# A change to a kernel

A Trainium2 kernel in Tile. Each change is traced through the code before it is run; then its result is given, and at the end why.

## The inputs

From the reference program:

~~~python
D_MODEL = 1024
BATCH = 1
SEQ = 512
DEPTH = 1
CTX_LEN = 256
GRID_W = 64
HY_WIDTH = 512
HY_BANDS = 16
HY_EMB = 2 * HY_BANDS + 1
HY_FILTER_ORDER = 64
HY_DECAY_TARGET = 1e-2
HY_DECAY_SHORT = 0.3
HY_DECAY_LONG = 1.5
RW_HEADS = 8
RW_HEAD = 64
RW_WIDTH = RW_HEADS * RW_HEAD
LORA_W = 64
LORA_A = 64
LORA_G = 128
RW_LN_EPS = 64e-5
SCAN_DIRECTIONS = (False, True)
HY_COLS = 3 * HY_WIDTH
RW_COLS = 3 * RW_WIDTH + LORA_W + LORA_A + LORA_G
GATE_COLS = 2 * D_MODEL
IN_COLS = HY_COLS + RW_COLS + GATE_COLS
RW_SPLITS = (RW_WIDTH, 2 * RW_WIDTH, 3 * RW_WIDTH, 3 * RW_WIDTH + LORA_W, 3 * RW_WIDTH + LORA_W + LORA_A)
STATE_LO = RW_WIDTH
STATE_HI = 3 * RW_WIDTH + LORA_W + LORA_A
N_EXPERTS = 16
D_EXPERT = 2048
EC_CAPACITY = 2
NORM_EPS = 1e-6
kernel_name = 'hyena_rwkv7_ec_moe_diffusion_block'
~~~

The reference program's inputs, by name, type and shape:

~~~text
x: float32 [1, 512, 1024]
c: float32 [1, 1024]
ctx: float32 [1, 256, 1024]
c_ctx: float32 [1024]
mod_w: float32 [1, 1024, 6144]
mod_b: float32 [1, 6144]
norm1_pre: float32 [1, 1024]
norm1_post: float32 [1, 1024]
norm2_pre: float32 [1, 1024]
norm2_post: float32 [1, 1024]
w_in: float32 [1, 1024, 5376]
hy_conv_w: float32 [1, 3, 1536]
hy_conv_b: float32 [1, 1536]
hy_ffn_w1: float32 [1, 33, 64]
hy_ffn_b1: float32 [1, 64]
hy_ffn_w2: float32 [1, 64, 64]
hy_ffn_b2: float32 [1, 64]
hy_ffn_w3: float32 [1, 64, 1024]
hy_freq: float32 [1, 64]
hy_bias: float32 [1, 512]
hy_proj: float32 [1, 512, 1024]
rw_mu: float32 [1, 2, 1792]
rw_w0: float32 [1, 2, 512]
rw_w_up: float32 [1, 2, 64, 512]
rw_a0: float32 [1, 2, 512]
rw_a_up: float32 [1, 2, 64, 512]
rw_g_up: float32 [1, 128, 512]
rw_k_k: float32 [1, 512]
rw_k_a: float32 [1, 512]
rw_r_k: float32 [1, 8, 64]
rw_ln_g: float32 [1, 512]
rw_ln_b: float32 [1, 512]
rw_proj: float32 [1, 512, 1024]
w_out: float32 [1, 1024, 1024]
router_w: float32 [1, 1024, 16]
exp_w1: float32 [1, 16, 1024, 2048]
exp_w3: float32 [1, 16, 1024, 2048]
exp_w2: float32 [1, 16, 2048, 1024]
~~~

## The kernel

This version passes the check below. Parts that the changes do not touch are left out, as marked.

~~~python
import math
from contextlib import ExitStack
import numpy as np
import concourse.bass as bass
import concourse.tile as tile
from concourse import mybir
F32 = mybir.dt.float32
F32R = mybir.dt.float32r
BF16 = mybir.dt.bfloat16
AF = mybir.ActivationFunctionType
ALU = mybir.AluOpType
AX = mybir.AxisListType
PSUM = bass.MemoryType.PSUM
P = 128
D = 1024
T = 512
CT = 256
S = T + CT
HYW = 512
HY = 1536
RW = 1792
NE = 16
CAP = 64
DF = 2048
KD = D // P
C = 64
NCH = S // C
NCC = CT // C
BASE = 16
NM0 = 4
NST = 1
# ... lines 32 to 35 left out
PJO = ((1, 0), (0, 1))
HPB = 300
NPW = 256
NRAW = 2
NW3 = 2
NGT = 3
EWS = ((0,), (0,), (0,))
NMW, NW2, NWH = 2, 5, 3
FW = 72 + 64 + 2 * HYW
# ... lines 45 to 52 stand in the diff
ROWSPLIT = 12
def row_places():
    at, place, t = 0, {}, 0
    for n, (name, k) in enumerate(ROWS):
        if n == ROWSPLIT:
            t, at = 1, 0
        place[name] = (t, at, k)
        at += k
    return place
PLACE = row_places()
def tables():
# ... lines 64 to 71 left out
    gt, ge = s[:, None] > t[None, :], s[:, None] >= t[None, :]
# ... lines 73 to 89 left out
    at, where, parts = 0, {}, []
# ... lines 91 to 95 left out
    tt = np.concatenate([np.arange(0, T, 2), np.arange(1, T, 2)])
# ... lines 97 to 115 left out
def laid_out(inputs):
    a = {n: np.asarray(v) for n, v in inputs.items()}
    out = {n: np.ascontiguousarray(a[n]) for n in _PLAIN}
    cols = np.zeros((2, P, P), np.float32)
    for name, (t, at, k) in PLACE.items():
        cols[t, at:at + k] = a[name].reshape(k, P)
    out["cols"] = np.ascontiguousarray(cols.transpose(2, 0, 1))
    fw = np.zeros((64, FW), np.float32)
    fw[:33, 0:64] = a["hy_ffn_w1"][0]
    for q, name in enumerate(("hy_freq", "hy_ffn_b1", "hy_ffn_b2")):
# ... lines 126 to 131 left out
    lay = lambda v, shape, order: np.ascontiguousarray(v.reshape(shape).transpose(order))
    out["w_in"] = lay(a["w_in"], (KD, P, -1, P), (2, 1, 0, 3))
    out["mod_w"] = lay(a["mod_w"], (2, 4, P, 24, 256), (3, 0, 2, 1, 4))
    for n in ("exp_w1", "exp_w3"):
# ... lines 136 to 148 stand in the diff
            return A.activation(out, in_, func, scale=scale, **kw)
        return A.activation(out, in_, func, bias=bias, scale=scale, **kw)
    def tt(e, out, a, b, op):
        e.tensor_tensor(out, a, b, op=op)
    def stt(out, a, s, b, op0, op1):
        V.scalar_tensor_tensor(out, a, s, b, op0=op0, op1=op1)
    def ts(e, out, a, s1, s2=None, op0=ALU.mult, op1=None):
        kw = {} if op1 is None else {"op1": op1}
        e.tensor_scalar(out, a, s1, s2, op0=op0, **kw)
    def parts(hi, lo, raw, e=V):
        act(hi, raw, AF.Copy)
        tt(e, lo, raw, hi, ALU.subtract)
    cp = ctx.enter_context(tc.tile_pool(name="const", bufs=1))
    raws = ctx.enter_context(tc.tile_pool(name="raw", bufs=NRAW))
    zl = cp.tile([P, P], BF16, name="zl")
    V.memset(zl, 0.0)
    def raw_tile(name):
        return raws.tile([P, 1024], F32, tag="raw", name=name)
# ... lines 167 to 173 left out
    cols = cp.tile([P, 2, P], F32, name="cols")
# ... lines 175 to 182 left out
    g_d = tc.dram_tile([16, P, T], F32, name="g_d")
    h_d = tc.dram_tile([4, P, KD, T // 4], F32, name="h_d")
# ... lines 185 to 189 left out
    w_in = I["w_in"]
    with ExitStack() as t1:
        ps = t1.enter_context(tc.tile_pool(name="ps", bufs=1, space=PSUM))
        def bank(tag, bufs, name):
            return ps.tile([P, 512], F32, tag=tag, bufs=bufs, name=name)
        def pmm(name):
            return bank("mm", 1, name)
        def pfl(name):
            return bank("fl", 1, name)
# ... lines 199 to 209 left out
        tp = tw.enter_context(tc.tile_pool(name="t1", bufs=1))
# ... lines 211 to 228 left out
        def taps(dst, pt, n, before, centre, after, bias=0.0):
# ... lines 230 to 237 left out
        sc = tp.tile([P, KD, 32], F32, name="sc")
        sg = tp.tile([P, T], F32, name="sg")
# ... lines 240 to 297 left out
        p1 = t1.enter_context(ExitStack())
# ... lines 299 to 423 left out
        with ExitStack() as e3:
            hp = e3.enter_context(tc.tile_pool(name="hy", bufs=1))
# ... lines 426 to 445 left out
                    kh = hp.tile([P, 4, P], F32, tag="t_", bufs=1, name=f"kh{i}{q}")
# ... lines 447 to 551 left out
            for f in range(4):
# ... lines 553 to 558 left out
                t_ = hp.tile([P, 2, HYW], F32, tag="t_", name=f"t_{f}")
# ... lines 560 to 565 left out
            for g in range(4):
# ... lines 567 to 573 left out
                act(yo, po[:, 0:256], AF.Copy)
# ... lines 575 to 578 left out
                act(z, z, AF.Copy, scale=col("hy_bias", g))
                stt(yy, yy, hinv[:, g:g + 1], z, ALU.mult, ALU.add)
                tt(V, yy, yy, u[:, g, :], ALU.mult)
                SY.dma_start(out=u_d[g], in_=yy)
# ... lines 583 to 614 stand in the diff
                SY.dma_start(out=x_d.rearrange("m a s t -> (m a s t)").rearrange("(p f) -> p f", p=P), in_=zx[:, 0:f])
            xfs = [rp.tile([P, 2, 2, 4, C], F32, name=f"xf{i}") for i in range(2)]
            for xf in xfs:
                G.memset(xf, 0.0)
            def blocks(dram, first, n, width=C):
                return bass.AP(dram.tensor, dram.offset + first * (width + 1) * width,
# ... lines 621 to 655 stand in the diff
                ap = ap.rearrange("p (a c t) -> p a c t", a=2, t=C)
# ... lines 657 to 692 stand in the diff
                    tt(G, flat(w1), flat(gs), flat(w1), ALU.subtract)
                    tt(G, F[:, 0:3, gi, 0], g3[:, 0:3, C - 1], gm[:, 1:4], ALU.add)
                    tt(G, F[:, 0:3, gi, 1], g3[:, 6:3:-1, C - 1], gm[:, 7:4:-1], ALU.add)
                    act(F[:, 0:3, gi, :], F[:, 0:3, gi, :], AF.Exp, scale=DECAY)
                    act(F[:, 3, gi, 0:1], g3[:, 3, C - 1:C], AF.Exp, scale=DECAY)
                    act(F[:, 3, gi, 1:2], gm[:, 4:5], AF.Exp, scale=DECAY)
                    if bt:
                        act(FE[:, gi, 0:1], gm[:, 0:1], AF.Exp, scale=DECAY)
                        act(FE[:, gi, 1:2], g3[:, 7, C - 1:C], AF.Exp, scale=DECAY)
                    b_ = bs[g].rearrange("p (a t) -> p a t", a=2)
                    if bt == 1:
# ... lines 704 to 723 stand in the diff
                        act(flat(ax), flat(ta), AF.Identity, bias=al, scale=be)
# ... lines 725 to 755 stand in the diff
                            tt(V, M[h][:, gi, d], pss[h][:, 4 * C * d:4 * C * d + 4 * C].rearrange("p (j t) -> p j t", t=C),
                               mask.rearrange("p (j t) -> p j t", j=1).to_broadcast([P, 4, C]), ALU.mult)
# ... lines 758 to 772 stand in the diff
                V.tensor_copy(rt_[F_], nb[F_])
                at = lambda t, o, *dims: bass.AP(t.tensor, t.offset + o, [[t.ap[0][0], 2 * n], *map(list, dims)])
                G.memset(rb, 0.0)
                G.memset(at(rb, 0, [BASE + 1, BASE]), 1.0)
                def contract(out_, sizes, x, y):
# ... lines 778 to 801 stand in the diff
                jx = lambda a, j: 3 - j if a else j
                for gi in range(2):
                    for a in range(2):
                        for h in range(2):
                            m0 = 2 * gi + h
                            src = bass.AP(x_d.tensor, x_d.offset + (2 * (m0 + a * 15 * 4) + a) * 33 * 32,
                                          [[32, 32], [(1 - 2 * a) * 8 * 33 * 32, 16], [1, 32]])
                            SY.dma_start(out=XX[R[h][a], gi].rearrange("p q j t -> p (q j) t"), in_=src)
                def each(fn):
                    for gi in range(2):
                        for j in range(4):
                            for h in range(2):
                                for a in range(2):
# ... lines 815 to 843 stand in the diff
                            r = R[h][a]
                            src = XX[r, gi, 1:3, ::-1] if a else XX[r, gi, 2:0:-1]
                            if h:
                                G.tensor_copy(XF[r, gi, :, :, FC[a]], src)
                            else:
                                act(XF[r, gi, :, :, FC[a]], src, AF.Copy)
# ... lines 850 to 856 stand in the diff
                        if h:
                            V.tensor_copy(XF[r, :, a, :, FC[1 - a]], p3(pz)[r])
                        else:
# ... lines 860 to 923 stand in the diff
                            tt(V, flat4(st), flat4(four(p3)), by4(F[:, j]), ALU.mult)
# ... lines 925 to 940 stand in the diff
                        y_ = bass.AP(y_.tensor, y_.offset + c0 * C, [[y_.ap[0][0], P], [T, 2], [(c1 - c0) * C, 2], [1, C]])
                        if bt == 1:
# ... lines 943 to 1020 stand in the diff
        tw.close()
    w2p = ctx.enter_context(tc.tile_pool(name="w2p", bufs=NW2, side="right"))
    slots, chunks = [w2p], [0]
    def wchunk(name):
# ... lines 1025 to 1027 left out
    t2 = ctx.enter_context(ExitStack())
    ps = t2.enter_context(tc.tile_pool(name="ps2", bufs=1, space=PSUM))
    def bank(tag, bufs, name):
        return ps.tile([P, 512], F32, tag=tag, bufs=bufs, name=name)
# ... lines 1032 to 1037 left out
    mp = t2.enter_context(tc.tile_pool(name="moe", bufs=1))
    xn = mp.tile([P, 4, D], F32, name="xn")
    sm = mp.tile([P, 4, 8], F32, name="sm")
    rt = mp.tile([P, KD, NE], F32, name="rt")
    x1_d = tc.dram_tile([4, P, D], F32, name="x1_d")
    EW = [[(V, G)[i] for i in x] for x in EWS]
    def halves(w, k, name, es):
        src = w.rearrange("(k p) f -> p k f", p=P)
# ... lines 1046 to 1048 left out
        for i in range(0, k, n):
            raw = raw_tile(f"w_{name}{i}").rearrange("p (k f) -> p k f", k=n)
# ... lines 1051 to 1059 left out
    with ExitStack() as e4:
# ... lines 1061 to 1064 left out
        with ExitStack() as e3:
            pj = e3.enter_context(tc.tile_pool(name="pj", bufs=1))
# ... lines 1067 to 1087 left out
                    gt = pj.tile([P, T], F32, tag="gt", bufs=NGT, name=f"gg{i}{q}")
# ... lines 1089 to 1101 left out
        V.tensor_reduce(out=rts, in_=rtm[:, 1].rearrange("p k e -> p e k"), axis=AX.X, op=ALU.add)
        all1 = op.tile([P, P], F32, name="all1")
        G.memset(all1, 1.0)
        pt = bank("tr", 2, "prt")
# ... lines 1106 to 1142 left out
    mp = t2.enter_context(tc.tile_pool(name="moe2", bufs=1))
# ... lines 1144 to 1151 left out
    V.tensor_reduce(out=sx[:, :, 0], in_=lg, axis=AX.X, op=ALU.max)
    tt(V, lg, lg, bc(sx[:, :, 0:1]), ALU.subtract)
    act(lg, lg, AF.Exp)
    V.tensor_reduce(out=sx[:, :, 1], in_=lg, axis=AX.X, op=ALU.add)
    V.reciprocal(sx[:, :, 2], sx[:, :, 1])
    tt(V, lg, lg, bc(sx[:, :, 2:3]), ALU.mult)
    pt = bank("tr", 2, "pta")
# ... lines 1159 to 1163 left out
    src = affT
    for r in range(CAP // 8):
        V.max(out=m8, in_=src)
        V.match_replace(out=work[r % 2], in_to_replace=m8, in_values=src, imm_value=-1.0)
        src = work[r % 2]
    sel = work[(CAP // 8) % 2]
    one = mp.tile([NE, T], F32, tag="ye", bufs=2, name="one")
    G.memset(one, 1.0)
    ts(V, sel, src, 0.0, None, ALU.is_lt)
    V.tensor_tensor_scan(posm, one, sel, 0.0, op0=ALU.mult, op1=ALU.add)
# ... lines 1174 to 1176 left out
    pt = bank("tr", 2, "ptp")
# ... lines 1178 to 1200 left out
        pb = bank("tr", 2, f"pbp{q}")
        mm(pb, sel, affT, start=True, stop=True)
        gb = mp.tile([P, T], F32, tag="gb", name=f"gb{q}")
        act(gb, pb, AF.Copy)
        pb = bank("tr", 2, f"pbq{q}")
        mm(pb, sel, posm, start=True, stop=True)
# ... lines 1207 to 1266 left out
        s_ = sm[:, n, :]
# ... lines 1268 to 1272 left out
        SY.dma_start(out=out[0, n * P:(n + 1) * P, :], in_=fo[n])
# ... lines 1274 to 1279 left out
    arrays, I = {}, {}
# ... lines 1281 to 1289 left out
~~~

## The check

Each version is built for the chip and then run in the instruction-level simulator with its race detector on. The run must end, and the outputs must be finite and agree with the reference within bounds. A version can fail by a data race, a semaphore race, a deadlock, NaN or inf, wrong values, a read of memory that it has not written, or a refusal by the build. The simulator fills memory that was never written with NaN and refuses most reads of bytes that still belong to an earlier tile. Tile gives a tile its slot at its first write; tiles of one tag take their slots in the order in which the code first writes them, while other ready work may be reordered; a deadlock over slots is found when the kernel is built.

## Change 1, to the kernel above

~~~diff
--- before.py
+++ after.py
@@ -45,8 +45,9 @@
 DECAY = -math.exp(-0.5) / 2.0
 EPS = 1e-6
 EPS_LN = 64e-5
-GRP, HOP = 0.65, 1.45
 NMS, NAR, NBK, NUV, NBT = (3, 2), 3, 1, 2, 2
+WORDS = {"k3": 3 * T}
+TWO = {}
 ROWS = [("c", 8), ("c_ctx", 8), ("norm1_pre", 8), ("rw_mu", 28), ("rw_w0", 8), ("rw_a0", 8), ("rw_k_k", 4),
         ("rw_k_a", 4), ("rw_r_k", 4), ("rw_ln_g", 4), ("rw_ln_b", 4), ("hy_bias", 4), ("norm2_pre", 8),
         ("hy_conv_w", 36), ("hy_conv_b", 12), ("mod_b", 48)]
@@ -136,13 +137,147 @@
         out[n] = lay(a[n], (NE, KD, P, 4, 512), (0, 3, 2, 1, 4))
     out["exp_w2"] = lay(a["exp_w2"], (NE, 4, 4, P, D), (0, 1, 3, 2, 4))
     return out
+class Plan:
+    def __init__(self, nc):
+        self.on, self.ops, self.open, self.nc = False, [], None, nc
+        self.last = {}
+    def engine(self, name):
+        real, plan = getattr(self.nc, name), self
+        class Proxy:
+            def __getattr__(self, what):
+                f = getattr(real, what)
+                if not plan.on:
+                    return f
+                return lambda *a, **k: plan.add(name, what, f, a, k)
+        return Proxy()
+    def cut(self):
+        self.open = None
+    @staticmethod
+    def region(ap):
+        lo, hi = 0, 0
+        for s, n in list(ap.ap)[1:]:
+            lo, hi = lo + min(0, s * (n - 1)), hi + max(0, s * (n - 1))
+        if str(ap.space).endswith(bass.MemoryType.DRAM):
+            return ap.tensor.name, 0, 1, 0, 1 << 40, True
+        w, n = ap.ap[0]
+        p, f = ap.offset // w, ap.offset % w
+        return ap.tensor.name, p, p + n, f + lo, f + hi + 1, False
+    def add(self, engine, what, f, a, k):
+        aps = [x for x in list(a) + list(k.values()) if isinstance(x, bass.AP) and hasattr(x.tensor, "name")]
+        out = k.get("out", a[0] if a else None)
+        outs = [out] + ([k["accum_out"]] if "accum_out" in k else [])
+        reads = [self.region(x) for x in aps if not any(x is o for o in outs)]
+        writes = [self.region(x) for x in outs]
+        if engine == "tensor":
+            writes = [(w[0], w[1], w[2], 0, 1 << 30, False) for w in writes]
+        n = lambda x: math.prod(m for _, m in list(x.ap)[1:])
+        size = n(k["in_"]) if what == "tensor_reduce" else n(out)
+        call = (f, a, k)
+        if engine == "tensor":
+            lhs = a[1]
+            rows, cols = lhs.ap[0][1], n(lhs)
+            single = lhs.dtype == F32R or what == "transpose"
+            t = 0.22 if what == "transpose" else 0.045 if rows <= 32 else 0.058 if min(rows, cols) <= 64 and not single else (
+                size * (0.00055 if single else 0.00175) + 0.02)
+            if self.open is not None:
+                o = self.open
+                o["calls"].append(call)
+                o["cost"] += t
+                o["reads"] += reads
+                o["writes"] += writes
+                return None
+            self.open = dict(e=engine, calls=[call], cost=0.15 + t, lat=0.35, reads=reads, writes=writes)
+            self.ops.append(self.open)
+            return None
+        self.open = None
+        if what == "dma_start":
+            src = k["in_"]
+            run = list(src.ap)[-1][1] * 4 if list(src.ap)[-1][0] == 1 else 4
+            size = math.prod(m for _, m in src.ap) * 4
+            cost, lat = 0.07, 2.2 + size / (180e3 if run >= 512 else 60e3)
+        elif engine == "gpsimd":
+            cost, lat = 0.1 + 0.0023 * size, 0.1
+        elif engine == "scalar":
+            cost, lat = 0.15 + 0.0009 * size, 0.15
+        else:
+            cost, lat = 0.07 + (0.0021 if what == "tensor_tensor_scan" else 0.00103) * size, 0.13
+        self.ops.append(dict(e=engine, calls=[call], cost=cost, lat=lat, reads=reads, writes=writes))
+        return None
+    def run(self, tc):
+        self.on, self.open = False, None
+        ops, seen = self.ops, {}
+        hit = lambda x, y: x[1] < y[2] and y[1] < x[2] and x[3] < y[4] and y[3] < x[4]
+        for i, o in enumerate(ops):
+            o["i"], o["pred"], o["succ"] = i, {}, []
+            def after(j, full):
+                if j != i:
+                    o["pred"][j] = o["pred"].get(j, False) or full
+            for r in o["reads"]:
+                for j, w in seen.setdefault(r[0], ([], []))[0]:
+                    if hit(r, w):
+                        after(j, True)
+            for w in o["writes"]:
+                ws, rs = seen.setdefault(w[0], ([], []))
+                for j, x in rs:
+                    if hit(w, x):
+                        after(j, True)
+                if not w[5]:
+                    for j, x in ws:
+                        if hit(w, x):
+                            after(j, True)
+                inside = lambda x: w[1] <= x[1] and x[2] <= w[2] and w[3] <= x[3] and x[4] <= w[4] and not w[5]
+                ws[:] = [x for x in ws if not inside(x[1])]
+                rs[:] = [x for x in rs if not inside(x[1])]
+            for w in o["writes"]:
+                seen[w[0]][0].append((i, w))
+            for r in o["reads"]:
+                seen[r[0]][1].append((i, r))
+            for j in o["pred"]:
+                ops[j]["succ"].append(i)
+        for o in reversed(ops):
+            o["rank"] = o["cost"] + max((o["lat"] + ops[j]["rank"] for j in o["succ"]), default=0.0)
+        left = [len(o["pred"]) for o in ops]
+        ready = {}
+        for o in ops:
+            o["from"] = 0.0
+            if not o["pred"]:
+                ready.setdefault(o["e"], []).append(o)
+        free, order = {}, []
+        while any(ready.values()):
+            best = None
+            for e, rs in ready.items():
+                if rs:
+                    t = free.get(e, 0.0)
+                    o = min(rs, key=lambda o: (max(t, o["from"]), -o["rank"]))
+                    s = max(t, o["from"])
+                    if best is None or s < best[0]:
+                        best = (s, o)
+            s, o = best
+            ready[o["e"]].remove(o)
+            free[o["e"]] = s + o["cost"]
+            order.append(o)
+            for j in o["succ"]:
+                p = ops[j]
+                p["from"] = max(p["from"], s + o["cost"] + o["lat"])
+                left[j] -= 1
+                if not left[j]:
+                    ready.setdefault(p["e"], []).append(p)
+        self.span = max(free.values())
+        with tc.manual_schedule():
+            for o in order:
+                for f, a, k in o["calls"]:
+                    f(*a, **k)
+        self.ops = []
 def program(nc, tc, I, out, dbg=None):
     ctx = ExitStack()
-    V, G, A, TE, SY = nc.vector, nc.gpsimd, nc.scalar, nc.tensor, nc.sync
+    plan = Plan(nc)
+    V, G, A, TE, SY = (plan.engine(e) for e in ("vector", "gpsimd", "scalar", "tensor", "sync"))
+    cut = plan.cut
     def dump(name, ap):
         if dbg and name in dbg:
             SY.dma_start(out=dbg[name], in_=ap)
-    mm = TE.matmul
+    def mm(*a, **k):
+        return TE.matmul(*a, **k)
     def act(out, in_, func, bias=0.0, scale=1.0, accum=None):
         kw = {} if accum is None else {"accum_out": accum}
         if func == AF.Copy:
@@ -583,32 +718,33 @@
                 if dbg and "yhy" in dbg:
                     SY.dma_start(out=dbg["yhy"][:, g, :], in_=yy)
         p1.close()
-        def gates(i, q, h):
-            pt = pfl(f"pgate{q}{i}")
-            for n in range(4):
-                o = HY + RW + ((i + n) % 2) * D + ((i + n) // 2) * P
-                w = raw_tile(f"w_gate{q}{i + n}").rearrange("p (k f) -> p k f", k=KD)
-                SY.dma_start(out=w, in_=w_in[o // P])
-                for k in range(KD):
-                    mm(pt[:, P * n:P * n + P], w[:, k, :], h[:, k, :], start=k == 0, stop=k == KD - 1)
-                    if k % 4 == 3:
-                        yield 0.9, 0.0
-            t_ = fp.tile([P, T], F32, tag="stg", bufs=NST, name=f"gt{q}{i}")
-            act(t_, pt, AF.Tanh, scale=0.5)
-            SY.dma_start(out=g_d[i:i + 4, :, q * P:q * P + P].rearrange("n p t -> p n t"),
-                         in_=t_.rearrange("p (n t) -> p n t", n=4))
         we.close()
         with ExitStack() as e2:
-            fp = e2.enter_context(tc.tile_pool(name="fp", bufs=1, side="right"))
-            rq = e2.enter_context(tc.tile_pool(name="rq", bufs=1))
             rp = e2.enter_context(tc.tile_pool(name="rw", bufs=1))
             fwd_seq = list(range(NCH))
             bwd_seq = list(range(NCC - 1, -1, -1)) + list(range(NCH - 1, NCC - 1, -1))
             seqs = (fwd_seq, bwd_seq)
             HR = (slice(0, 64), slice(64, 128))
+            rings = {}
+            def turns(key, make, n):
+                r = rings.setdefault(key, [[], 0])
+                if len(r[0]) < n:
+                    r[0].append(make(f"{key}_{len(r[0])}"))
+                r[1] += 1
+                return r[0][(r[1] - 1) % n]
+            def buf(key, shape, n=1):
+                size = math.prod(shape[1:])
+                t = turns(key, lambda name: rp.tile([P, WORDS.get(key, size)], F32, name=name), TWO.get(key, n))[:, 0:size]
+                if len(shape) == 2:
+                    return t
+                d = "abcdef"[:len(shape) - 1]
+                return t.rearrange(f"p ({' '.join(d)}) -> p {' '.join(d)}", **dict(zip(d[1:], shape[2:])))
+            sbank = lambda key, n, name: turns("ps" + key, lambda name: bank(key, n, name), n)
+            smm = lambda name: sbank("mm", 1, name)
+            sfl = lambda name: sbank("fl", 1, name)
             N_d = [tc.dram_tile([32, C + 1, C], F32, name=f"N_d{n}") for n in range(2)]
             X_d = [tc.dram_tile([64, 2, 33, 32], F32, name=f"X_d{n}") for n in range(2)]
-            zx = rq.tile([P, 3 * T], F32, tag="k3", name="zx")
+            zx = buf("k3", [P, 3 * T])
             G.memset(zx, 0.0)
             for x_d in X_d:
                 f = x_d.shape[0] * 2 * 33 * 32 // P
@@ -621,35 +757,31 @@
                                [[BASE * (width + 1), n * width // BASE], [width, BASE], [1, BASE]])
             us = []
             for g in range(4):
-                ur = rq.tile([P, 2, 2, P], F32, tag="gs", name=f"ur{g}")
+                ur = buf("gs", [P, 2, 2, P])
                 A.dma_start(out=ur, in_=I["ups"][g])
                 u_ = rp.tile([P, 2, 2, P], F32R, name=f"us{g}")
                 act(u_, ur, AF.Copy)
                 for i in range(2):
                     tt(G, u_[HR[1 - i], i], ur[HR[1 - i], i], u_[HR[1 - i], i], ALU.subtract)
                 us.append(u_)
+            def gates(i, q, h):
+                pt = sfl(f"pgate{q}{i}")
+                for n in range(4):
+                    o = HY + RW + ((i + n) % 2) * D + ((i + n) // 2) * P
+                    w = turns("raw", raw_tile, NRAW).rearrange("p (k f) -> p k f", k=KD)
+                    SY.dma_start(out=w, in_=w_in[o // P])
+                    for k in range(KD):
+                        mm(pt[:, P * n:P * n + P], w[:, k, :], h[:, k, :], start=k == 0, stop=k == KD - 1)
+                        if k % 4 == 3:
+                            cut()
+                t_ = buf("stg", [P, T], NST)
+                act(t_, pt, AF.Tanh, scale=0.5)
+                SY.dma_start(out=g_d[i:i + 4, :, q * P:q * P + P].rearrange("n p t -> p n t"),
+                             in_=t_.rearrange("p (n t) -> p n t", n=4))
             bs = [rp.tile([P, T], F32, name=f"bs{g}") for g in range(4)]
             Y = [rp.tile([P, 2, T], F32, name=f"Y{i}") for i in range(2)]
             state = [None, None]
-            done, filled, levelled = set(), set(), set()
-            clock = [0.0]
-            def weave(streams):
-                at, wait, todo = [0.0] * len(streams), [None] * len(streams), list(range(len(streams)))
-                while todo:
-                    free = [i for i in todo if wait[i] is None or wait[i]()]
-                    i = next((i for i in free if at[i] <= clock[0]), None)
-                    if i is None:
-                        clock[0] = min(at[i] for i in free)
-                        continue
-                    wait[i] = None
-                    r = next(streams[i], False)
-                    if r is False:
-                        todo.remove(i)
-                    elif callable(r):
-                        wait[i] = r
-                    else:
-                        clock[0] += r[0]
-                        at[i] = clock[0] + r[1]
+            plan.on = True
             def both(ap, bt):
                 if bt == 0:
                     return ap.rearrange("p (a c t) -> p a c t", a=1, t=C).to_broadcast([P, 2, 4, C])
@@ -657,36 +789,36 @@
                 return ap if bt == 1 else ap[:, ::-1]
             def pieces(u):
                 sg, bt, nm = u["sg"], u["bt"], u["nm"]
-                W = 2 * C if bt else C
-                AR = u["AR"] = rp.tile([P, 2, 2, 4, W], F32, tag="AR", bufs=NAR, name=f"AR{nm}")
-                BK = u["BK"] = rp.tile([P, 2, 2, 4, 2, C], F32, tag="BK", bufs=NBK, name=f"BK{nm}")
-                F = u["F"] = rp.tile([P, 4, 2, 2], F32, tag="F", bufs=3, name=f"F{nm}")
-                FE = u["FE"] = rp.tile([P, 2, 2], F32, tag="FE", bufs=3, name=f"FE{nm}")
+                AA = u["AA"] = buf("AA", [P, 2, 2, 4, C], NAR)
+                AR = u["AR"] = buf("AR", [P, 2, 2, 4, C], NAR) if bt else None
+                BK = u["BK"] = buf("BK", [P, 2, 2, 4, 2, C], NBK)
+                F = u["F"] = buf("F", [P, 4, 2, 2], 3)
+                FE = u["FE"] = buf("FE", [P, 2, 2], 3)
                 n = T if bt else CT
                 b4 = lambda t: t.rearrange("p a (c t) -> p a c t", t=C)
                 for gi in range(2):
                     g = 2 * sg + gi
                     e = f"{nm}{gi}"
-                    k3 = rq.tile([P, 3, n], F32, tag="k3", name=f"k3{e}")
+                    k3 = buf("k3", [P, 3, n])
                     SY.dma_start(out=k3, in_=k3_d[g][:, :, CT:] if bt else k3_d[g][:, :, 0:CT])
-                    w1 = rq.tile([P, 2, CT], F32, tag="w1", name=f"w1{e}")
-                    ta = rq.tile([P, 2, CT], F32, tag="ta", name=f"ta{e}")
+                    w1 = buf("w1", [P, 2, CT])
+                    ta = buf("ta", [P, 2, CT])
                     for d in range(2):
                         part = 0 if bt == 0 else 1 + ((bt == 2) != (d == 1))
                         sl = slice(CT * part, CT * (part + 1))
-                        pus = pmm(f"pus{e}{d}")
+                        pus = smm(f"pus{e}{d}")
                         for i, dst in enumerate((w1, ta)):
                             pu = pus[:, CT * i:CT * (i + 1)]
                             mm(pu, us[g][:, i, d, :], lh[:, i, sl], start=True, stop=False)
                             mm(pu, us[g][HR[i], i, d, :], ll[HR[i], sl], start=False, stop=True)
                             b0 = 14 + 8 * i + 4 * d + g
                             act(dst[:, d], pu, AF.Tanh, bias=par[:, b0:b0 + 1], scale=0.5)
-                        yield 0.7, 2.0
+                        cut()
                     flat = lambda t: t.rearrange("p a t -> p (a t)")
                     ts(V, flat(w1), flat(w1), 1.0, None, ALU.add)
-                    gs = rq.tile([P, 2, CT], F32, tag="gs", name=f"gs{e}")
+                    gs = buf("gs", [P, 2, CT])
                     V.tensor_tensor_scan(flat(gs), K("cmask"), flat(w1), 0.0, op0=ALU.mult, op1=ALU.add)
-                    gm = rq.tile([P, 8], F32, tag="gm", bufs=2, name=f"gm{e}")
+                    gm = buf("gm", [P, 8], 2)
                     g3 = flat(gs).rearrange("p (c t) -> p c t", t=C)
                     V.tensor_copy(gm, g3[:, :, 31])
                     tt(V, g3, g3, gm.rearrange("p (c a) -> p c a", a=1).to_broadcast([P, 8, C]), ALU.subtract)
@@ -704,20 +836,20 @@
                         ts(V, b_, ta, par[:, 46 + g:47 + g], par[:, 50 + g:51 + g], ALU.mult, ALU.add)
                     elif bt == 2:
                         stt(b_[:, ::-1], ta, par[:, 46 + g:47 + g], b_[:, ::-1], ALU.mult, ALU.add)
-                    E1 = rq.tile([P, 2, CT], F32, tag="E1", name=f"E1{e}")
-                    E3 = rq.tile([P, 2, CT], F32, tag="E3", name=f"E3{e}")
+                    E1 = buf("E1", [P, 2, CT])
+                    E3 = buf("E3", [P, 2, CT])
                     xs_ = ((w1, gs, DECAY), (gs, w1, -DECAY))
                     for d, (x1, x2, sgn) in enumerate(xs_):
                         act(E1[:, d], x1[:, d], AF.Exp, scale=sgn)
                         act(E3[:, d], x2[:, d], AF.Exp, scale=-sgn)
-                    tt(V, AR[:, gi, :, :, 0:C], both(k3[:, 0], bt), b4(E1), ALU.mult)
+                    tt(V, AA[:, gi], both(k3[:, 0], bt), b4(E1), ALU.mult)
                     if bt:
-                        rz = rq.tile([P, T], F32, tag="rz", name=f"rz{e}")
+                        rz = buf("rz", [P, T])
                         SY.dma_start(out=rz, in_=cz_d[g][:, CT:])
-                        E2 = rq.tile([P, 2, CT], F32, tag="E1", name=f"E2{e}")
+                        E2 = buf("E1", [P, 2, CT])
                         for d, (x1, x2, sgn) in enumerate(xs_):
                             act(E2[:, d], x2[:, d], AF.Exp, scale=sgn)
-                        tt(G, AR[:, gi, :, :, C:], both(rz, bt), b4(E2), ALU.mult)
+                        tt(G, AR[:, gi], both(rz, bt), b4(E2), ALU.mult)
                     for s_ in range(2):
                         ax = gs if s_ == 0 else ta
                         be, al = par[:, 30 + 8 * s_ + g:31 + 8 * s_ + g], par[:, 34 + 8 * s_ + g:35 + 8 * s_ + g]
@@ -725,31 +857,31 @@
                         tt(V, flat(ax), flat(ax), flat(E3), ALU.mult)
                         tt(G if s_ else V, BK[:, gi, :, :, s_, :], b4(ax), both(k3[:, 1 + s_], bt), ALU.mult)
                     if bt == 2:
-                        kr = rq.tile([P, T], F32, tag="E3", name=f"kr{g}")
-                        vz = rq.tile([P, T], F32, tag="w1", name=f"vz{g}")
+                        kr = buf("E3", [P, T])
+                        vz = buf("w1", [P, T])
                         SY.dma_start(out=vz, in_=cz_d[8 + g][:, CT:])
                         for r, n3 in ((HR[0], 2), (HR[1], 1)):
                             tt(G, kr[r], k3[r, n3], rz[r], ALU.mult)
                         tt(V, bs[g], bs[g], kr, ALU.mult)
-                        pb = pmm(f"pbs{g}")
+                        pb = smm(f"pbs{g}")
                         mm(pb, K("bones"), bs[g], start=True, stop=True)
                         tt(V, bs[g], pb, vz, ALU.mult)
-                        yield 0.9, 0.0
+                        cut()
             at = lambda d, j: 3 - j if d else j
             def scores(u, part):
-                nm, AR, BK = u["nm"], u["AR"], u["BK"]
-                M = [rp.tile([P, 2, 2, 4, C], F32, tag=f"M{h}{part}", bufs=NMS[part], name=f"M{nm}{h}{part}") for h in range(2)]
+                nm, AR, BK = u["nm"], u["AR" if part else "AA"], u["BK"]
+                M = [buf(f"M{h}{part}", [P, 2, 2, 4, C], NMS[part]) for h in range(2)]
                 u["MA" if part == 0 else "MR"] = M
                 cols_ = slice(C * part, C * part + C)
                 for gi in range(2):
-                    pss = [bank("sc", 2, f"ps{nm}{gi}{part}{h}") for h in range(2)]
+                    pss = [sbank("sc", 2, f"ps{nm}{gi}{part}{h}") for h in range(2)]
                     for d in range(2):
                         for j in range(4):
                             o = C * (4 * d + j)
                             for r in HR:
                                 for h in range(2):
                                     bk = BK[HR[h], gi, d, at(d, j)].rearrange("p a t -> p (a t)")
-                                    mm(pss[h][r, o:o + C], bk[:, r], AR[HR[h], gi, d, at(d, j), cols_], start=True, stop=True)
+                                    mm(pss[h][r, o:o + C], bk[:, r], AR[HR[h], gi, d, at(d, j)], start=True, stop=True)
                     for h in range(2):
                         for d in range(2):
                             mask = K("maskb" if d else "maskf")[:, cols_]
@@ -758,15 +890,15 @@
                         if part == 0:
                             SY.dma_start(out=u["N_d"][2 * gi + h::4, 0:C].rearrange("m s t -> s m t"),
                                          in_=M[h][HR[h], gi].rearrange("p d j t -> p (d j) t"))
-                    yield 1.2, 1.0
+                    cut()
             def inverses(u):
                 n = 64
                 nm = u["nm"]
-                nb = rp.tile([P, BASE, BASE], F32, tag="nb", name=f"nb{nm}")
-                rb = rp.tile([P, BASE, BASE], F32, tag="rb", name=f"rb{nm}")
-                rt_ = rp.tile([P, BASE, BASE], F32, tag="rt", name=f"rt{nm}")
-                pr = rp.tile([P, 512], F32, tag="pr", name=f"pr{nm}")
-                pa = rp.tile([P, 64], F32, tag="pa", name=f"pa{nm}")
+                nb = buf("nb", [P, BASE, BASE])
+                rb = buf("rb", [P, BASE, BASE])
+                rt_ = buf("rt", [P, BASE, BASE])
+                pr = buf("pr", [P, 512])
+                pa = buf("pa", [P, 64])
                 SY.dma_start(out=nb, in_=blocks(u["N_d"], 0, 32))
                 F_, B_ = slice(0, n), slice(n, 2 * n)
                 V.tensor_copy(rt_[B_], nb[B_].rearrange("p a b -> p b a"))
@@ -778,24 +910,23 @@
                     p_ = pr[0:2 * n, 0:math.prod(sizes)].rearrange("p (a b c) -> p a b c", b=sizes[1], c=sizes[2])
                     tt(V, p_, x, y, ALU.mult)
                     V.tensor_reduce(out=out_, in_=p_, axis=AX.X, op=ALU.add)
-                with tc.high_priority(offset=HPB):
-                    for i in range(1, 4):
-                        contract(at(rb, 16 * i, [68, 4], [1, i]), (4, i, i),
-                                 at(rb, 0, [68, 4], [1, i], [16, i]), at(rt_, i, [68, 4], [0, i], [16, i]))
-                    for m, o in ((4, 0), (4, 136), (8, 0)):
-                        a_ = 8 * m if o else 0
-                        contract(at(pa, a_, [m, m], [1, m]), (m, m, m),
-                                 at(rt_, o + m, [1, m], [0, m], [16, m]), at(rb, o, [0, m], [1, m], [16, m]))
-                        contract(at(rb, o + 16 * m, [16, m], [1, m]), (m, m, m),
-                                 at(rb, o + 17 * m, [16, m], [0, m], [1, m]), at(pa, a_, [0, m], [1, m], [m, m]))
+                for i in range(1, 4):
+                    contract(at(rb, 16 * i, [68, 4], [1, i]), (4, i, i),
+                             at(rb, 0, [68, 4], [1, i], [16, i]), at(rt_, i, [68, 4], [0, i], [16, i]))
+                for m, o in ((4, 0), (4, 136), (8, 0)):
+                    a_ = 8 * m if o else 0
+                    contract(at(pa, a_, [m, m], [1, m]), (m, m, m),
+                             at(rt_, o + m, [1, m], [0, m], [16, m]), at(rb, o, [0, m], [1, m], [16, m]))
+                    contract(at(rb, o + 16 * m, [16, m], [1, m]), (m, m, m),
+                             at(rb, o + 17 * m, [16, m], [0, m], [1, m]), at(pa, a_, [0, m], [1, m], [m, m]))
                 V.tensor_copy(rt_, rb.rearrange("p a b -> p b a"))
                 SY.dma_start(out=blocks(u["X_d"], 0, 64, 32), in_=rb)
                 SY.dma_start(out=blocks(u["X_d"], 64, 64, 32), in_=rt_)
             def levels(u):
                 nm, M, x_d = u["nm"], u["MA"], u["X_d"]
-                XX = rp.tile([P, 2, 4, 4, 32], F32, tag="XX", name=f"X{nm}")
-                PP = rp.tile([P, 2, 2, 4, 32], F32, tag="PP", name=f"PP{nm}")
-                P2 = rp.tile([P, 2, 4, 32], F32, tag="P2", name=f"P2{nm}")
+                XX = buf("XX", [P, 2, 4, 4, 32])
+                PP = buf("PP", [P, 2, 2, 4, 32])
+                P2 = buf("P2", [P, 2, 4, 32])
                 XF = u["X"] = u["xf"]
                 R = [[slice(64 * h + 32 * a, 64 * h + 32 * a + 32) for a in range(2)] for h in range(2)]
                 FC = (slice(0, 32), slice(32, 64))
@@ -815,29 +946,29 @@
                                     fn(R[h][a], h, a, gi, j)
                 def m32(out_, lhs, rhs, r, c):
                     mm(out_, lhs, rhs, start=True, stop=True, tile_position=(r.start, c.start))
-                plv = lambda n: bank("lv", 1, f"lv{nm}{n}")
+                plv = lambda n: sbank("lv", 1, f"lv{nm}{n}")
                 p3 = lambda pt: pt[:, 0:CT].rearrange("p (g j t) -> p g j t", g=2, t=32)
                 p4 = lambda pt: pt.rearrange("p (i g j t) -> p i g j t", i=2, g=2, t=32)
                 pp = plv(0)
                 for i in range(2):
                     each(lambda r, h, a, g, j: m32(p4(pp)[r, i, g, jx(a, j)], M[h][r, g, a ^ i, j, FC[a]], XX[r, g, 3 * i, jx(a, j)], r, r))
-                yield 1.6, HOP
+                cut()
                 mk = K("p16").rearrange("p (i a t) -> p i a t", i=2, a=1).to_broadcast([P, 2, 8, 32])
                 tt(V, PP.rearrange("p i g j t -> p i (g j) t"), pp.rearrange("p (i c t) -> p i c t", i=2, t=32), mk, ALU.mult)
                 py = plv(1)
                 each(lambda r, h, a, g, j: m32(p3(py)[r, g, j], XX[r, g, 2, j], PP[r, 0, g, j], r, r))
-                yield 0.8, 0.0
+                cut()
                 x0 = XX[:, :, 0].rearrange("p g j t -> p g (j t)")
                 tt(V, x0, py[:, 0:CT].rearrange("p (g c) -> p g c", g=2), x0, ALU.add)
                 px = plv(2)
                 for i in range(2):
                     each(lambda r, h, a, g, j: m32(p4(px)[r, i, g, j], PP[r, i, g, j], XX[r, g, 2 - i, j], r, r))
-                yield 1.6, HOP
+                cut()
                 x12 = XX[:, :, 2:0:-1].rearrange("p g i j t -> p i g (j t)")
                 tt(V, x12, px.rearrange("p (i g c) -> p i g c", i=2, g=2), x12, ALU.add)
                 pq = plv(3)
                 each(lambda r, h, a, g, j: m32(p3(pq)[R[h][1 - a], g, j], M[h][r, g, a, j, FC[1 - a]], XX[r, g, 0, jx(a, j)], r, R[h][1 - a]))
-                yield 0.8, HOP
+                cut()
                 for gi in range(2):
                     for h in range(2):
                         for a in range(2):
@@ -850,7 +981,7 @@
                 V.tensor_copy(P2, p3(pq))
                 pz = plv(4)
                 each(lambda r, h, a, g, j: m32(p3(pz)[r, g, j], P2[R[h][1 - a], g, j], XX[R[h][1 - a], g, 1, jx(1 - a, j)], R[h][1 - a], r))
-                yield 0.8, HOP
+                cut()
                 for a in range(2):
                     for h in range(2):
                         r = R[h][a]
@@ -860,64 +991,60 @@
                             act(XF[r, :, a, :, FC[1 - a]], p3(pz)[r], AF.Copy)
             def values(u):
                 nm, sg, bt, BK = u["nm"], u["sg"], u["bt"], u["BK"]
-                UV = u["UV"] = rp.tile([P, 2, 2, 4, P], F32, tag="UV", bufs=NUV, name=f"UV{nm}")
-                BT = u["BT"] = rp.tile([P, 2, 2, 4, P], F32, tag="BT", bufs=NBT, name=f"BT{nm}")
-                u4 = UV.rearrange("p g d j (h i) -> p (g d j) h i", h=2)
-                G.memset(u4[0:64, :, 0], 0.0)
-                G.memset(u4[64:128, :, 1], 0.0)
+                UV = u["UV"] = [buf(f"UV{h}", [P, 2, 2, 4, C], NUV) for h in range(2)]
+                BT = u["BT"] = buf("BT", [P, 2, 2, 4, P], NBT)
                 for gi in range(2):
                     src = vt_d[2 * sg + gi].rearrange("(c t) p -> t c p", t=C)
                     for d in range(2):
                         cs = seqs[d][4 * bt:4 * bt + 4]
                         for h in range(2):
                             s_ = src[:, min(cs):min(cs) + 4, 64 * h:64 * h + 64]
-                            SY.dma_start(out=UV[HR[1 - h], gi, d, :, 64 * h:64 * h + 64], in_=s_[:, ::-1] if d else s_)
+                            SY.dma_start(out=UV[h][HR[1 - h], gi, d], in_=s_[:, ::-1] if d else s_)
                 for gi in range(2):
                     for d in range(2):
-                        pt = bank("sc", 2, f"pb{nm}{gi}{d}")
+                        pt = sbank("sc", 2, f"pb{nm}{gi}{d}")
                         for j in range(4):
                             transpose(pt[:, j * P:(j + 1) * P], BK[:, gi, d, 3 - j if d else j].rearrange("p a t -> p (a t)"))
                         act(BT[:, gi, d].rearrange("p j t -> p (j t)"), pt, AF.Copy)
-                        yield 1.0, 1.0
+                        cut()
             def steps(u):
                 nm, sg, bt = u["nm"], u["sg"], u["bt"]
-                M, X, UV, BT, AR, F = (u[n] for n in ("MA", "X", "UV", "BT", "AR", "F"))
+                M, X, UV, BT, AA, AR, F = (u[n] for n in ("MA", "X", "UV", "BT", "AA", "AR", "F"))
                 quad = [(gi, d, h) for gi in range(2) for d in range(2) for h in range(2)]
                 four = lambda pt: pt[:, 0:4 * C].rearrange("p (g d i) -> p g d i", g=2, d=2)
                 flat4 = lambda t: t.rearrange("p g d i -> p (g d) i")
                 by4 = lambda f: f.rearrange("p g d -> p (g d)").rearrange("p (a o) -> p a o", o=1).to_broadcast([P, 4, C])
-                new_state = lambda n: rp.tile([P, 2, 2, C], F32, tag=f"st{sg}", bufs=2, name=f"st{nm}{n}")
-                st, t_st = state[sg], 0.0
+                new_state = lambda n: buf(f"st{sg}", [P, 2, 2, C], 2)
+                st = state[sg]
                 if bt:
                     old, st = st, new_state("e")
                     tt(V, flat4(st), flat4(old), by4(u["FE"]), ALU.mult)
-                    t_st = clock[0] + 0.9
                 for j in range(4):
                     lc = (j, 3 - j)
                     first = bt == 0 and j == 0
-                    X1 = rp.tile([P, 2, 2, C], F32, tag="X1", bufs=2, name=f"X1{nm}{j}")
-                    p1 = bank("st", 2, f"p1{nm}{j}")
+                    X1 = buf("X1", [P, 2, 2, C], 2)
+                    p1 = sbank("st", 2, f"p1{nm}{j}")
                     for gi, d, h in quad:
-                        mm(four(p1)[HR[h], gi, d], M[h][:, gi, d, j], UV[:, gi, d, j, 64 * h:64 * h + 64],
+                        mm(four(p1)[HR[h], gi, d], M[h][HR[1 - h], gi, d, j], UV[h][HR[1 - h], gi, d, j],
                            start=gi == 0 and d == 0, stop=first and gi == 1 and d == 1)
-                    yield GRP, max(0.0, t_st - clock[0] - GRP)
+                    cut()
                     if not first:
                         for gi, d, h in quad:
-                            mm(four(p1)[HR[h], gi, d], AR[HR[h], gi, d, lc[d], 0:C], st[HR[h], gi, d], start=False,
+                            mm(four(p1)[HR[h], gi, d], AA[HR[h], gi, d, lc[d]], st[HR[h], gi, d], start=False,
                                stop=gi == 1 and d == 1)
                     V.tensor_copy(X1, four(p1))
-                    yield GRP, HOP
-                    p2 = bank("st", 2, f"p2{nm}{j}")
+                    cut()
+                    p2 = sbank("st", 2, f"p2{nm}{j}")
                     for gi, d, h in quad:
                         mm(four(p2)[HR[h], gi, d], X[HR[h], gi, d, j], X1[HR[h], gi, d], start=True, stop=True)
-                    V.tensor_copy(UV[0:64, :, :, j, 0:64], four(p2)[0:64])
-                    act(UV[64:128, :, :, j, 64:128], four(p2)[64:128], AF.Copy)
-                    yield GRP, HOP
+                    V.tensor_copy(UV[0][0:64, :, :, j], four(p2)[0:64])
+                    act(UV[1][64:128, :, :, j], four(p2)[64:128], AF.Copy)
+                    cut()
                     old = st
                     if bt < 2 or j < 3:
-                        p3 = bank("st", 2, f"p3{nm}{j}")
+                        p3 = sbank("st", 2, f"p3{nm}{j}")
                         for gi, d, h in quad:
-                            mm(four(p3)[HR[h], gi, d], BT[:, gi, d, j, 64 * h:64 * h + 64], UV[:, gi, d, j, 64 * h:64 * h + 64],
+                            mm(four(p3)[HR[h], gi, d], BT[:, gi, d, j, 64 * h:64 * h + 64], UV[h][:, gi, d, j],
                                start=True, stop=True)
                         st = new_state(j)
                         if first:
@@ -925,16 +1052,15 @@
                         else:
                             tt(V, st, four(p3), old, ALU.add)
                             tt(V, flat4(st), flat4(st), by4(F[:, j]), ALU.mult)
-                        t_st = clock[0] + GRP + HOP + 0.4
-                        yield GRP, 0.0
+                        cut()
                     if bt:
-                        yb = bank("ya", 1, f"yb{nm}{j}")
+                        yb = sbank("ya", 1, f"yb{nm}{j}")
                         for gi, d, h in quad:
-                            mm(four(yb)[HR[h], gi, d], UV[:, gi, d, j, 64 * h:64 * h + 64], u["MR"][h][:, gi, d, j],
+                            mm(four(yb)[HR[h], gi, d], UV[h][:, gi, d, j], u["MR"][h][:, gi, d, j],
                                start=gi == 0 and d == 0, stop=False)
-                        yield GRP, 0.0
+                        cut()
                         for gi, d, h in quad:
-                            mm(four(yb)[HR[h], gi, d], old[HR[h], gi, d], AR[HR[h], gi, d, lc[d], C:2 * C], start=False,
+                            mm(four(yb)[HR[h], gi, d], old[HR[h], gi, d], AR[HR[h], gi, d, lc[d]], start=False,
                                stop=gi == 1 and d == 1)
                         c0, c1 = (seqs[d][4 * bt + j] - NCC for d in range(2))
                         y_ = Y[sg]
@@ -943,78 +1069,64 @@
                             act(y_, four(yb), AF.Copy)
                         else:
                             tt(V, y_, four(yb), y_, ALU.add)
-                        yield GRP, 0.0
+                        cut()
                 state[sg] = st
             def epilogue(g):
                 y = Y[g // 2][:, g % 2]
                 if dbg and "ysum" in dbg:
                     SY.dma_start(out=dbg["ysum"][:, g, :], in_=y)
-                pep = lambda n: bank("sc", 2, f"{n}{g}")
-                gup = rq.tile([P, P], F32, tag="gm2", name=f"gup{g}")
-                A.dma_start(out=gup, in_=I["rw_g_up"][0][:, g * P:(g + 1) * P])
+                pep = lambda n: sbank("sc", 2, f"{n}{g}")
+                gup = buf("gm2", [P, P])
+                SY.dma_start(out=gup, in_=I["rw_g_up"][0][:, g * P:(g + 1) * P])
                 pm_ = pep("pmu")
                 mm(pm_, K("bones"), y, start=True, stop=True)
                 stt(y, pm_, -1.0 / C, y, ALU.mult, ALU.add)
-                yield 0.9, 2.5
-                sq = rq.tile([P, T], F32, tag="rz", name=f"sq{g}")
+                cut()
+                sq = buf("rz", [P, T])
                 act(sq, y, AF.Square)
                 pm_ = pep("pva")
                 for i in range(4):
                     mm(pm_[:, 2 * i:2 * i + 2], sq[:, i * P:(i + 1) * P], K("bones")[:, 0:65:64], start=True, stop=True)
-                yield 0.9, 3.5
-                v8 = rq.tile([P, 8], F32, tag="v8", name=f"v8{g}")
+                cut()
+                v8 = buf("v8", [P, 8])
                 act(v8, pm_[:, 0:8], AF.Sqrt, bias=par[:, 55:56], scale=1.0 / C)
                 V.reciprocal(v8, v8)
-                vw = rq.tile([P, 8, C], F32, tag="E3", name=f"vw{g}")
+                vw = buf("E3", [P, 8, C])
                 A.copy(out=vw, in_=v8.rearrange("p (h a) -> p h a", a=1).to_broadcast([P, 8, C]))
                 vw = vw.rearrange("p h c -> p (h c)")
                 pm_ = pep("pvb")
                 for i in range(4):
                     mm(pm_[:, i * P:(i + 1) * P], vw[:, i * P:(i + 1) * P], ident, start=True, stop=True)
-                yield 1.0, 0.0
+                cut()
                 tt(V, y, pm_, y, ALU.mult)
                 ts(V, y, y, col("rw_ln_g", g), col("rw_ln_b", g), ALU.mult, ALU.add)
                 tt(G, y, y, bs[g], ALU.add)
                 pg = pep("pg")
                 mm(pg, gup, sg, start=True, stop=True)
-                yield 0.9, 0.0
+                cut()
                 stt(y, pg, 0.5, y, ALU.mult, ALU.mult)
                 SY.dma_start(out=y_d[g], in_=y)
                 if dbg and "yrw" in dbg:
                     SY.dma_start(out=dbg["yrw"][:, g, :], in_=y)
             units = [dict(sg=n % 2, bt=n // 2, nm=f"{n % 2}{n // 2}", N_d=N_d[n % 2], X_d=X_d[n % 2], xf=xfs[n % 2]) for n in range(6)]
-            def unit(n):
-                u = units[n]
-                yield lambda: n < 3 or n - 3 in done
-                yield lambda: n < 1 or n - 1 in filled
-                yield from pieces(u)
-                yield 0.0, 10.0
-                yield from scores(u, 0)
+            for u in units:
+                pieces(u)
+                scores(u, 0)
                 inverses(u)
-                t_inv = clock[0] + 22.0
-                yield lambda: n < 2 or n - 2 in done
                 if u["bt"]:
-                    yield from scores(u, 1)
-                yield from values(u)
-                filled.add(n)
-                yield lambda: n < 1 or n - 1 in levelled
-                yield 0.0, max(0.0, t_inv - clock[0])
-                yield from levels(u)
-                levelled.add(n)
-                yield from steps(u)
-                done.add(n)
-            def endings(sg):
-                yield lambda: 4 + sg in done
-                for g in (2 * sg, 2 * sg + 1):
-                    yield from epilogue(g)
-            def all_gates():
-                for q in range(4):
-                    hh = fp.tile([P, KD, T // 4], F32, tag="hh", name=f"hh{q}")
-                    SY.dma_start(out=hh, in_=h_d[q])
-                    for i in range(0, 16, 4):
-                        yield from gates(i, q, hh)
-            with tc.manual_schedule(engines={mybir.EngineType.PE}):
-                weave([unit(n) for n in range(6)] + [endings(0), endings(1), all_gates()])
+                    scores(u, 1)
+                values(u)
+                levels(u)
+                steps(u)
+                if u["bt"] == 2:
+                    for g in (2 * u["sg"], 2 * u["sg"] + 1):
+                        epilogue(g)
+            for q in range(4):
+                hh = buf("hh", [P, KD, T // 4])
+                SY.dma_start(out=hh, in_=h_d[q])
+                for i in range(0, 16, 4):
+                    gates(i, q, hh)
+            plan.run(tc)
             ts(V, modA[:, 1, :, 0], mcol[:, 3, :, 0], 1.0, None, ALU.add)
             tt(V, modA[:, 1, :, 0], modA[:, 1, :, 0], col("norm2_pre", 0, 8), ALU.mult)
             dump("mcol", mcol)
~~~

### Trace

1. Hunks in diff order.
 - Constants: `GRP, HOP` go; `WORDS = {"k3": 3 * T}` and an empty `TWO` come.
 - `class Plan` records engine calls, derives edges and emits in list-schedule order. Engines become proxies, `mm` a late-binding function.
 - `gates` moves; pools `fp` and `rq` go; `turns`, `buf` and `sbank` give fixed rings in `rp` and in PSUM.
 - `weave`, the yields, `clock` and `done` go; `plan.on = True`.
 - `pieces`: `AR` is split into `AA` and `AR`. `scores` picks one of them.
 - `inverses` and `levels`: buffers and cuts only.
 - `values`: `UV` becomes two tiles without memsets. `steps`: the first `p1` matmul contracts 64 rows instead of 128.
 - `epilogue`: `gup` moves to SY. The driver runs units in order, then gates, then `plan.run(tc)`.

2. Can `Plan.run` lose an edge? Reads look up all earlier overlapping writes. Writes look up earlier reads and, off DRAM, earlier writes. An access is pruned only if `inside(x[1])` of a write that already depends on it, so later accesses keep the order transitively. In-place calls drop the read by `x is o`, but the write still hits the earlier write. DRAM uses the whole tensor and is never pruned: N_d of unit 2 is written after unit 0's read, which is after unit 0's write. It closes.

3. Is `region` right for odd patterns? For `b_[:, ::-1]` the step is -1 and `lo = -(n-1)`, so the whole row is covered. For Y's hand-built AP, w = 1024 and f = offset % 1024; the `(c1 - c0) * C` step may be negative and goes into `lo`. Zero steps add nothing. PE writes take columns 0 to 1<<30, so the whole bank is covered on those partitions.

4. Can a merged PE group swallow a needed order? `add` sets `self.open = None` for any non-tensor call, and `cut()` does the same. A group is consecutive PE work, so its union of reads and writes is safe. The two halves of p1 and of yb are separate ops, tied by a write-after-write edge.

5. Ring lifetimes in program order. BK has one slot and each unit finishes before the next, so it holds. `st` has two: j=1 has old in slot A and new in slot B, yb reads A, and j=2 writes A only after that read. PSUM "st" has two: p1 is copied to X1 before p3 takes its slot. "lv" has one: P2 is copied out of pq before pz. "sc" has two, one per h. Banks are mm 1, fl 1, sc 2, lv 1, st 2, ya 1, which is 8. It closes.

6. Deadlock? Emission follows `left[j]` reaching zero, so it is topological, and each ring tile is created once. Slots are not reused inside the plan. No wait cycle arises.

7. Space. AR was 3 × 8 KiB; AA plus AR is 3 × 4 + 3 × 4 KiB. UV was 2 × 8 KiB and is now 2 tiles × 2 × 4 KiB. hh (4 KiB) and stg (2 KiB) move from right to left. Total unchanged. Shapes: `vz`, `kr` and `vw` are 512 words in 512-word rings; zx is 1536 words, as `WORDS` says.

8. Uninitialised UV? `values` loads `UV[h][HR[1 - h], gi, d]`. p1 reads only `HR[1 - h]`. p2 results fill `UV[0][0:64, :, :, j]` and `UV[1][64:128, :, :, j]` before p3 and yb read all 128 rows. Every byte read has a writer. The old zero rows contributed zero, so the 64-row product is equal. AA is written in `pieces` for all bt; AR only for bt>0, and its readers sit under `if bt`.

9. Where does the 64-row matmul sit in the array? For h=0, `M[h][HR[1 - h], gi, d, j]` starts at partition 64 and writes `HR[0]`: row tile 64, column 0. For h=1 it is row tile 0, column 64. Formerly K was 128 and there was no row tile.

10. Does another row tile then write the same bank and quadrant? At bt=0, j=0 `first` skips the second part. At j=1, eight matmuls go out, the last two at (64,0) and (0,64). Then `AA[HR[h], gi, d, lc[d]]` with `st[HR[h], gi, d]`, `start=False`, goes to `four(p1)[HR[h], gi, d]`. For h=0 that is row tile 0, column 0, into partitions 0-63 of the same bank p1, 64 fp32 columns.

11. What orders these? Only `cut()` and the plan edge, both on PE: queue order, with no semaphore between two TensorE instructions. The Trainium skill's PSUM page says different row tiles may not access one bank at once, that software must synchronise them, and that two row tiles into one bank × quadrant raise the collision from four columns up. Its TensorE page says tiles with different row groups run concurrently. This recurs at j=1,2,3 of each bt=0 unit and at every j of later units.

12. Do neighbours break the same rule? `scores` gives each h its own bank, so each bank has one row tile. `levels` maps one row tile to each quadrant of a bank within each product, and VectorE (for the h=0 half of pz, ScalarE) reads each product out before the next one takes the bank. X times X1 is HR[h] to HR[h]. yb mixes K=128 with HR[h], which share rows. In pus ScalarE's Tanh reads the bank between the two half-row matmuls, and the second waits for that read. Only p1 pairs disjoint row tiles on one quadrant with no other engine's read of the bank between them. If st is late, PE idles between the parts and the overlap may not happen; where st is ready they can be adjacent.

13. Weighing. The planner's edges, rings, space and UV contents hold. The one fault is p1: two row tiles accumulate into one bank × quadrant with only queue order. Whether the detector counts this pair is not settled by the printed lines, so passing keeps a real share. If it fails, the forecast is a PSUM bank conflict in `steps` at the first j=1.

Verdict before the run: it fails with a data race (chance of passing: 50 in 100).

### Result

The version failed with a data race.

~~~text
PsumBankConflict: PSUM bank conflict (core 0): PE WRITE(psst_1_2495) and the earlier PE WRITE(psst_1_2495) both use PSUM bank 6, partitions 0-31, and nothing orders them: the earlier instruction is PE instruction #1759 and engine PE is only synchronized with PE instructions through #1752. PSUM collision: two Tensor Engine matmuls from different row tiles (stationary operands at SBUF partitions 64 and 0, tiling mode 64x64) write the same PSUM bank quadrant (partitions 0-63 and 0-63) without ordering. The PE array runs different row tiles of one tiling mode concurrently; on trn2 this is NRT error 1004 (PSUM_COLLISION) at 4 or more fp32 columns per matmul and silently wrong sums at 1-2 columns.
Prior Instruction I-3438 :  PE Matmult out=[dt.float32@psst_1_2495_set+192:[[512, 64], [1, 64]]] in=[dt.float32@UV0_0_2486_set+66368:[[1024, 64], [1, 64]], dt.float32@M00_0_2477_set+66368:[[1024, 64], [1, 64]]] start_tensor_calc=False stop_tensor_calc=False tile_size=(64, 64) tile_position=(64, 0) 
Current Instruction I-3451 :  PE Matmult wait:S[DVE_49]>=457 out=[dt.float32@psst_1_2495_set:[[512, 64], [1, 64]]] in=[dt.float32@st0_0_2496_set:[[256, 64], [1, 64]], dt.float32@AA_0_2466_set+64:[[1024, 64], [1, 64]]] start_tensor_calc=False stop_tensor_calc=False tile_size=(64, 64) tile_position=(0, 0) 
~~~

## Trying a fix

Steps 9 to 11 found it: `UV0` times `M00` at tile (64, 0), I-3438, and `st0` times `AA` at (0, 0), I-3451, share bank 6 of p1. A repair must separate their banks; that keeps the 64-row product and needs no memsets.

~~~diff
--- before.py
+++ after.py
@@ -1027,11 +1027,11 @@
                     for gi, d, h in quad:
                         mm(four(p1)[HR[h], gi, d], M[h][HR[1 - h], gi, d, j], UV[h][HR[1 - h], gi, d, j],
-                           start=gi == 0 and d == 0, stop=first and gi == 1 and d == 1)
-                    cut()
+                           start=True, stop=True)
+                    V.tensor_copy(X1, four(p1))
                     if not first:
+                        q1 = sbank("st", 2, f"q1{nm}{j}")
                         for gi, d, h in quad:
-                            mm(four(p1)[HR[h], gi, d], AA[HR[h], gi, d, lc[d]], st[HR[h], gi, d], start=False,
-                               stop=gi == 1 and d == 1)
-                    V.tensor_copy(X1, four(p1))
+                            mm(four(q1)[HR[h], gi, d], AA[HR[h], gi, d, lc[d]], st[HR[h], gi, d], start=True, stop=True)
+                        tt(V, X1, four(q1), X1, ALU.add)
                     cut()
                     p2 = sbank("st", 2, f"p2{nm}{j}")
~~~

Each of the two products now has one row tile per quadrant of its bank, and VectorE adds them with one PSUM input. The ring keeps two `st` banks; p2 and p3 reuse them after reads of p1 and q1, so the planner has edges and no bank is added. The groups use disjoint columns and need no carried sum. A second fault hidden behind the stopped run, perhaps in later units or the epilogue, is the main risk. Chance of passing: 77 in 100.

The patched version passed the check.

The pass confirms that the check accepts `p1` and `q1` in separate banks; the patched version was not run on a chip. The patch cures the fault and keeps both the 64-row contraction and the split `UV`. It gives up the sum inside PSUM: VectorE does the addition, and after the first step `q1` takes the other `st` slot. The text before the patch says that a repair must separate the banks, which is too strict. A wait also serves: after the first step `p2` follows `p1` in one bank from another row tile, ordered by VectorE's copy of `p1`. The 128-row contraction of the kernel above passed the check as well.

## Why change 1 failed

By the Trainium skill's PSUM page, different row tiles of one tiling mode must not write one bank and quadrant unsynchronised. The message does not count queue order on TensorE as such synchronisation. Before the change the first half contracted all 128 rows of `M[h]` and `UV`, which protected it. A chip would be harmed where the two writes overlap; whether these would, given the DVE wait, is not run.

The trace in hindsight. The forecast was right, by the true cause: steps 9 to 11 decided it, and they hold. The message confirms j=1 as the place of the reported pair.

Two steps err in detail, without bearing on the verdict. Step 1 says `inverses` changes in buffers and cuts only, but the diff also drops `tc.high_priority(offset=HPB)` there. Step 3 gives `b_[:, ::-1]` a step of -1: `b_` is viewed as two halves of 256 words, so the reversed step is -256 over a count of 2 and `lo` is -256; the whole row is still covered.

The result settles the doubt in step 13: the detector counts this pair. It also shows that the wait on `st`, named in step 12 as a possible gap, is not accepted as ordering. The patched version passed with the two products in separate banks, so the run showed no second fault behind this one.

To carry over. When a contraction into a shared PSUM bank is narrowed to a row tile, compare the start partition of its stationary operand with those of the other matmuls writing that bank and quadrant; different row tiles of one tiling mode need a wait or an explicit drain, not just TensorE queue order, or separate banks.
